# A change to a kernel

A Trainium2 kernel in Tile for eight cores. Each change is traced through the code before it is run; then its result is given, and at the end why.

## The inputs

From the reference program:

~~~python
D_MODEL = 2048
BATCH = 1
SEQ = 256
DEPTH = 1
HEAD_DIM = 128
N_HEADS_TOTAL = D_MODEL // HEAD_DIM
N_DIFF_HEADS = N_HEADS_TOTAL // 2
N_MOBA_HEADS = N_HEADS_TOTAL - N_DIFF_HEADS
DIFF_SUB = HEAD_DIM // 2
DIFF_W = N_DIFF_HEADS * HEAD_DIM
MOBA_W = N_MOBA_HEADS * HEAD_DIM
MIX_W = DIFF_W + MOBA_W
IN_COLS = 3 * DIFF_W + 3 * MOBA_W
ROPE_THETA = 500000.0
ROT_FRACTION = 4
MOBA_BLOCK = 256
MOBA_TOPK = 3
MOBA_Q_CHUNK = 32
DIFF_Q_CHUNK = 128
FFN_DIM = 5632
CONV_W = 3
LN_EPS = 1e-5
RMS_EPS = 1e-5
DEEPNORM_ALPHA = (2.0 * DEPTH) ** 0.25
DEEPNORM_BETA = (8.0 * DEPTH) ** -0.25
DIFF_SCALE = DIFF_SUB ** -0.5
MOBA_SCALE = HEAD_DIM ** -0.5
kernel_name = "hymba_diffattn_moba_convffn_deepnorm"
_drawn_inputs = setup_float32
def setup_float32(seed: int = 0) -> dict:
    key = jax.random.key(0)
    ks = jax.random.split(key, 16)
    f32 = jnp.float32
    x = jax.random.normal(ks[0], (BATCH, SEQ, D_MODEL), f32)
    w_in = jax.random.normal(ks[1], (DEPTH, D_MODEL, IN_COLS), f32) * D_MODEL ** -0.5
    col_scale = np.ones((IN_COLS,), np.float32)
    col_scale[2 * DIFF_W:3 * DIFF_W] = DEEPNORM_BETA
    col_scale[3 * DIFF_W + 2 * MOBA_W:] = DEEPNORM_BETA
    w_in = w_in * jnp.asarray(col_scale)
    lambda_q1 = jax.random.normal(ks[2], (DEPTH, DIFF_SUB), f32) * 0.1
    lambda_k1 = jax.random.normal(ks[3], (DEPTH, DIFF_SUB), f32) * 0.1
    lambda_q2 = jax.random.normal(ks[4], (DEPTH, DIFF_SUB), f32) * 0.1
    lambda_k2 = jax.random.normal(ks[5], (DEPTH, DIFF_SUB), f32) * 0.1
    subln_g = 1.0 + 0.02 * jax.random.normal(ks[6], (DEPTH, HEAD_DIM), f32)
    w_out = jax.random.normal(ks[7], (DEPTH, MIX_W, D_MODEL), f32) * (MIX_W ** -0.5 * DEEPNORM_BETA)
    ln1_g = 1.0 + 0.02 * jax.random.normal(ks[8], (DEPTH, D_MODEL), f32)
    ln1_b = 0.02 * jax.random.normal(ks[9], (DEPTH, D_MODEL), f32)
    w_up = jax.random.normal(ks[10], (DEPTH, D_MODEL, 2 * FFN_DIM), f32) * (D_MODEL ** -0.5 * DEEPNORM_BETA)
    conv_w = jax.random.normal(ks[11], (DEPTH, CONV_W, FFN_DIM), f32) * CONV_W ** -0.5
    conv_b = 0.02 * jax.random.normal(ks[12], (DEPTH, FFN_DIM), f32)
    w_down = jax.random.normal(ks[13], (DEPTH, FFN_DIM, D_MODEL), f32) * (FFN_DIM ** -0.5 * DEEPNORM_BETA)
    ln2_g = 1.0 + 0.02 * jax.random.normal(ks[14], (DEPTH, D_MODEL), f32)
    ln2_b = 0.02 * jax.random.normal(ks[15], (DEPTH, D_MODEL), f32)
    return {"x": x, "w_in": w_in, "lambda_q1": lambda_q1, "lambda_k1": lambda_k1,
            "lambda_q2": lambda_q2, "lambda_k2": lambda_k2, "subln_g": subln_g,
            "w_out": w_out, "ln1_g": ln1_g, "ln1_b": ln1_b, "w_up": w_up,
            "conv_w": conv_w, "conv_b": conv_b, "w_down": w_down,
            "ln2_g": ln2_g, "ln2_b": ln2_b}
def setup_float32(seed=0):
    import zlib
    import numpy as np
    out = dict(_drawn_inputs(seed))
    spreads = {}
    factors = {'lambda_k2': 6.342,
     'subln_g': 22.26,
     'ln1_g': 7.716,
     'ln1_b': 7.487,
     'conv_b': 8.0,
     'ln2_g': 7.737,
     'ln2_b': 7.666}
    for name, (base, spread) in spreads.items():
        noise = np.random.default_rng([zlib.crc32(name.encode()), seed]).standard_normal(out[name].shape)
        drawn = base * np.exp(spread * noise) if base else spread * noise
        out[name] = __import__('jax').numpy.asarray(drawn.astype(out[name].dtype))
    for name, factor in factors.items():
        out[name] = (out[name] * factor).astype(out[name].dtype)
    return out
def setup_inputs():
    return {k: jnp.asarray(v).astype(jnp.bfloat16) for k, v in setup_float32(0).items()}
~~~

## The kernel

This version passes the check below. Parts that the changes do not touch are left out, as marked.

~~~python
import math
import numpy as np
import ml_dtypes
import concourse.bass as bass
from concourse import mybir
AF = mybir.ActivationFunctionType
ALU = mybir.AluOpType
AX = mybir.AxisListType
BF = mybir.dt.bfloat16
F32 = mybir.dt.float32
D = 2048
S = 256
P = 128
NC = 8
FF = 5632
FFC = FF // NC
ALPHA = 2.0 ** 0.25
LAM_INIT = 0.8 - 0.6 * math.exp(0.0)
LN_EPS = 1e-5
RMS_EPS = 1e-5
EPS_A = LN_EPS / (ALPHA * ALPHA)
def input_shard_spec():
    full = ("core_a", "core_b", "hbm")
    return {
        "w_out": (None, None, full),
        "w_down": (None, None, full),
        "conv_w": (None, None, full),
        "conv_b": (None, full),
    }
def _tables():
    theta = 500000.0
    pos = np.arange(S, dtype=np.float64)
    C = np.ones((2, P, S)); Sn = np.zeros((2, P, S)); R = np.zeros((2, P, P))
# ... lines 34 to 56 left out
    cs = np.concatenate([C, Sn, fl], axis=2).astype(np.float32)
# ... lines 58 to 62 left out
def kernel(tc, ins, outs):
# ... lines 64 to 69 left out
    SYNC = mybir.DependencyInfo(mybir.DependencyClass.Sync, mybir.DependencyReason.DATA)
    with tc.sbuf_pool(name="wts", bufs=1) as wp, \
# ... lines 72 to 74 left out
        def bank(name, dt=F32, n=512):
            return pp.tile([P, n], dt, name=name, tag="bank")
        im = kp.tile([P, 2 * P], BF, name="im")
        nc.scalar.dma_start(out=im[:], in_=im_d[:, :])
        ident, mask = im[:, 0:P], im[:, P:2 * P]
        xs = [kp.tile([P, D], BF, name=f"xs{t}", tag=f"xs{t}") for t in range(2)]
        nc.scalar.dma_start(out=xs[0][:], in_=ins["x"][0, 0:P, :])
        nc.scalar.preload_act_table_set("natural_log_exp_and_others")
        vecs = kp.tile([32, P], BF, name="vecs")
        nc.gpsimd.memset(vecs[:], 0.0)
        lamv = kp.tile([P, 4, 64], BF, name="lamv")
        for i, n in enumerate(["lambda_q1", "lambda_k1", "lambda_q2", "lambda_k2"]):
            nc.gpsimd.dma_start(out=lamv[:, i, :], in_=ins[n][0, :].partition_broadcast(P))
        sub = kp.tile([P, 1], BF, name="sub")
# ... lines 89 to 98 left out
        win = [wp.tile([P, 16, 256], BF, name=f"win{s}", tag=f"win{s}") for s in range(3)]
        def load_win(s, h):
            return nc.sync.dma_start(
                out=win[s][:, 8 * h:8 * h + 8, :],
                in_=ins["w_in"][0, 1024 * h:1024 * h + 1024, bass.ds(wcol + s * 1024, 256)]
                .rearrange("(k p) c -> p k c", p=P))
        load_win(0, 0)
        load_win(0, 1)
        rt = kp.tile([P, P], BF, name="rt")
        nc.sync.dma_start(out=rt[:], in_=rt_d[bass.ds(typ, 1), :, :].rearrange("o p m -> p (o m)"))
        cs = kp.tile([P, 529], F32, name="cs")
# ... lines 110 to 116 left out
        xo = kp.tile([P, 2, 256], BF, name="xo")
# ... lines 118 to 123 left out
        def paced(dma, depth, after):
            stream.append(dma.ins)
            if len(stream) > depth:
                tc.add_manual_dep(dma.ins, stream[-1 - depth].name, SYNC, reason="keep the DMA queue short")
            if after is not None:
                tc.add_manual_dep(dma.ins, after.ins.name, SYNC, reason="leave the DMA queue to the exchange")
        wo = wp.tile([P, 16, 256], BF, name="wo")
        wu = [wp.tile([P, 16, 2, n], BF, name=f"wu{n}") for n in (256, 448)]
        wut = wp.tile([P, 16, P], BF, name="wut")
        wd = wp.tile([P, 5, NC, 256], BF, name="wd")
        wdt = wp.tile([P, 4, 256], BF, name="wdt")
        gb2 = kp.tile([P, 2, 256], BF, name="gb2")
# ... lines 136 to 141 left out
        for c0, w, kn in ((0, wu[0], 4), (256, wu[1], 2)):
# ... lines 143 to 153 left out
        for i, n in enumerate(("ln2_g", "ln2_b")):
            queue.append((gb2[:, i, :], ins[n][0, bass.ds(pid * 256, 256)].partition_broadcast(P), 2))
        def load(n, after=None):
            for _ in range(min(n, len(queue))):
                dst, src, depth = queue.pop(0)
                paced(nc.sync.dma_start(out=dst, in_=src), depth, after)
        load(8)
        idle = kp.tile([P, 256], BF, name="idle")
        nc.vector.memset(idle[:], 0.0)
        ones_rms = kp.tile([P, P], BF, name="ones_rms")
        nc.vector.memset(ones_rms[:], 1.0 / P)
        sel = kp.tile([P, 4], BF, name="sel")
# ... lines 166 to 168 left out
        selm = kp.tile([2 * NC, 2, P], F32, name="selm")
        nc.vector.tensor_copy(selm[:], fl[0:2 * NC, 6:8].unsqueeze(2).to_broadcast([2 * NC, 2, P]))
        one = kp.tile([P, 1], F32, name="one")
        nc.vector.memset(one[:], 1.0)
        eps_rms = kp.tile([P, 1], F32, name="eps_rms")
        nc.vector.memset(eps_rms[:], RMS_EPS)
        eps_ln = kp.tile([P, 1], F32, name="eps_ln")
        nc.vector.memset(eps_ln[:], EPS_A)
        T2 = range(2)
        o_all = [kp.tile([P, NC, 2, P], BF, name=f"o_all{t}") for t in T2]
        YW = (P + 2, P)
        y_all = [kp.tile([P, NC, 2, YW[t]], BF, name=f"y_all{t}") for t in T2]
        yg = [kp.tile([P, 2, YW[t]], BF, name=f"yg{t}") for t in T2]
        st_all = [kp.tile([2 * NC, P], F32, name=f"st_all{t}") for t in T2]
        a_all = [[kp.tile([P, NC, P], BF, name=f"a_all{t}_{i}") for i in range(5)] for t in T2]
        a_tl = [kp.tile([P, NC + 1, P], BF, name=f"a_tl{t}") for t in T2]
        bs_all = [kp.tile([P, NC, 6], F32, name=f"bs_all{t}") for t in T2]
        z_all = [kp.tile([P, NC, 256], BF, name=f"z_all{t}") for t in T2]
        shared = [b[:] for b in (*o_all, *y_all, *st_all, *a_all[0], *a_all[1], *a_tl, *bs_all, *z_all)]
        with tc.collective(replica_groups=groups, shared_outs=shared, sems=22) as cc:
            sems = list(cc.sems)
            def allgather(dst, src, sem, pat):
                inc = cc.remote_dma_broadcast_einops(dst, src, remote_sem=sem, repeat=pat)
                cc.wait_inc(sem, inc, acquire=[dst])
            xT = [kp.tile([P, 16, P], BF, name=f"xT{t}", tag=f"xT{t}") for t in T2]
            def transpose_x(t, q, cp):
                pt = bank("pt", BF, 512)
                for k in range(4):
                    nc.tensor.transpose(pt[:, k * P:(k + 1) * P],
                                        xs[t][:, (4 * q + k) * P:(4 * q + k + 1) * P], ident)
                cp(xT[t][:, 4 * q:4 * q + 4, :].rearrange("p k q -> p (k q)"), pt[:])
            def warm(n):
                ps = bank("warm", n=256)
                for _ in range(n):
                    nc.tensor.matmul(ps[:], lhsT=idle[:, 0:P], rhs=idle[:], start=True, stop=True)
            def proj(ps, t, s, k0=0, k1=16):
                for k in range(k0, k1):
                    for h in range(2):
                        nc.tensor.matmul(ps[:, h * P:(h + 1) * P], lhsT=win[s][:, k, h * P:(h + 1) * P],
                                         rhs=xT[t][:, k, :], start=(h == 0 and k == 0), stop=(h == 1 and k == 15))
            v_sb = kp.tile([P, 2, 256], BF, name="v_sb")
            def proj_v(t, v_ps=None, k0=0, k1=16):
                v_ps = v_ps or bank("v")
                for k in range(k0, k1):
                    nc.tensor.matmul(v_ps[:, 0:256], lhsT=xT[t][:, k, :], rhs=win[2][:, k, :],
                                     start=(k == 0), stop=(k == 15))
                return v_ps
            def copy_v(t, v_ps):
                nc.scalar.copy(v_sb[:, t, :], v_ps[:, 0:256])
            kT = kp.tile([P, 2, S], BF, name="kT")
            qm = [kp.tile([P, 2, 2, P], BF, name=f"qm{t}") for t in T2]
            def rot_mm(ps, cp=nc.scalar.copy):
                b = tp.tile([P, S], BF, name="b", tag="ba")
                cp(b[:], ps[:, 0:S])
                rot = bank("rot", n=S)
                def mm():
                    nc.tensor.matmul(rot[:], lhsT=rt[:], rhs=b[:], start=True, stop=True)
                    return rot
                return mm
            def rotate(ps, t, dst, rm):
                cb, sb = (c[:, t * P:(t + 1) * P].unsqueeze(1).to_broadcast([P, 2, P]) for c in (Ct, St))
                t1 = tp.tile([P, 2, P], F32, name="t1", tag="t1")
                nc.vector.tensor_tensor(t1[:], ps[:, 0:S].rearrange("p (h q) -> p h q", h=2), cb, ALU.mult)
                rot = rm()
                t2 = tp.tile([P, 2, P], F32, name="t2", tag="t2")
                nc.vector.tensor_tensor(t2[:], rot[:].rearrange("p (h q) -> p h q", h=2), sb, ALU.mult)
                nc.vector.tensor_tensor(dst, t1[:], t2[:], ALU.add)
            def rope_q(ps, t, rm):
                qr = tp.tile([P, 2, P], BF, name="qr", tag="qr")
                rotate(ps, t, qr[:], rm)
                def scale():
                    nc.vector.tensor_scalar(qm[t][:, 0, :, :], qr[:], fl[:, 0:1], None, ALU.mult)
                    nc.vector.tensor_scalar(qm[t][:, 1, :, :], qr[:], fl[:, 1:2], None, ALU.mult)
                return scale
            def rope_k(ps, t, rm):
                rotate(ps, t, kT[:, :, t * P:(t + 1) * P], rm)
            nlam = kp.tile([P, 1], F32, name="nlam")
            gvec = kp.tile([P, 1], F32, name="gvec")
            vt = kp.tile([P, 28], F32, name="vt_sb")
            def smalls():
                lp = kp.tile([P, 2, 64], F32, name="lp")
                nc.vector.tensor_tensor(lp[:, 0, :], lamv[:, 0, :], lamv[:, 1, :], ALU.mult)
                nc.vector.tensor_tensor(lp[:, 1, :], lamv[:, 2, :], lamv[:, 3, :], ALU.mult)
                ls = kp.tile([P, 2], F32, name="ls")
                nc.vector.tensor_reduce(ls[:], lp[:], AX.X, ALU.add)
                le = kp.tile([P, 2], F32, name="le")
                nc.scalar.activation(le[:], ls[:], AF.Exp)
                nc.vector.tensor_tensor(nlam[:], le[:, 0:1], le[:, 1:2], ALU.subtract)
                nc.vector.tensor_scalar(nlam[:], nlam[:], LAM_INIT, fl[:, 3:4], ALU.add, ALU.mult)
            def vectors():
                nc.vector.tensor_scalar(gvec[:], sub[:], fl[:, 4:5], fl[:, 5:6], ALU.mult, ALU.add)
            def vectors2():
                vt_ps = bank("vt", BF, 64)
                nc.tensor.transpose(vt_ps[:, 0:32], vecs[:], im[0:32, 0:32])
                nc.vector.tensor_copy(vt[:], vt_ps[:, 0:28])
                nc.vector.tensor_copy(yg[0][:, :, P:P + 2], vt[:, 0:4].rearrange("p (v c) -> p c v", v=2))
            class Att:
                def __init__(self, t):
                    self.t, self.kw, self.nb = t, P * (t + 1), t + 1
                    self.nm = tp.tile([P, 2, 2], F32, name="nm")
                    self.sm = tp.tile([P, 2, 2], F32, name="sm")
                    self.pr = tp.tile([P, 2, 2, S], BF, name="pr", tag="fa")
                    self.rc = tp.tile([P, 2, 2], F32, name="rc")
                    self.dg = tp.tile([P, 2, 2, P], BF, name="dg", tag="bb")
                    self.sc, self.scv = {}, {}
                def scores(self, hs):
                    t, kw = self.t, self.kw
                    sc = bank("sc")
                    scv = sc[:].rearrange("p (h j k) -> p h j k", h=len(hs), j=2)[:, :, :, 0:kw]
                    for hi, h in enumerate(hs):
                        for j in range(2):
                            o = scv[:, hi, j, :]
                            nc.tensor.matmul(o, lhsT=qm[t][:, j, h, :], rhs=kT[:, h, 0:kw], start=True, stop=False)
                            nc.tensor.matmul(o[:, t * P:kw], lhsT=ident, rhs=mask, start=False, stop=True)
                        self.sc[h] = scv[:, hi, :, :]
                    self.scv[hs] = scv
                def maxima(self, hs):
                    nc.vector.tensor_reduce(self.nm[:, hs[0]:hs[-1] + 1, :], self.scv[hs], AX.X, ALU.max, negate=True)
                def exps(self, hs, js=(0, 1)):
                    for h in hs:
                        for j in js:
                            nc.scalar.activation(self.pr[:, h, j, 0:self.kw], self.sc[h][:, j, :], AF.Exp,
                                                 bias=self.nm[:, h, j:j + 1], accum_out=self.sm[:, h, j:j + 1])
                def factors(self, hs):
                    h0, h1 = hs[0], hs[-1] + 1
                    rc = self.rc
                    nc.vector.reciprocal(rc[:, h0:h1, :], self.sm[:, h0:h1, :])
                    nc.vector.tensor_scalar(rc[:, h0:h1, 1:2], rc[:, h0:h1, 1:2], nlam[:], None, ALU.mult)
                    for h in hs:
                        for j in range(2):
                            if h == 1 and len(hs) == 2:
                                nc.scalar.mul(self.dg[:, h, j, :], ident, rc[:, h, j:j + 1])
                            else:
                                nc.vector.tensor_scalar(self.dg[:, h, j, :], ident, rc[:, h, j:j + 1], None, ALU.mult)
                def weights(self, h):
                    nb = self.nb
                    if h == 0:
                        self.at = tp.tile([P, 512], BF, name="at_sb", tag="t1")
                    at_ps = bank("at", n=nb * P)
                    for kb in range(nb):
                        c = h * nb + kb
                        for j in range(2):
                            nc.tensor.matmul(at_ps[:, kb * P:(kb + 1) * P],
                                             lhsT=self.pr[:, h, j, kb * P:(kb + 1) * P],
                                             rhs=self.dg[:, h, j, :], start=(j == 0), stop=(j == 1))
                    cp = nc.scalar.copy if self.t == 0 or h == 0 else nc.vector.tensor_copy
                    cp(self.at[:, h * nb * P:(h + 1) * nb * P], at_ps[:])
                def values(self):
                    nb = self.nb
                    self.o_ps = bank("o")
                    for h in range(2):
                        for kb in range(nb):
                            c = h * nb + kb
                            nc.tensor.matmul(self.o_ps[:, h * P:(h + 1) * P], lhsT=v_sb[:, kb, h * P:(h + 1) * P],
                                             rhs=self.at[:, c * P:(c + 1) * P], start=(kb == 0), stop=(kb == nb - 1))
                    self.sq = tp.tile([P, S], BF, name="sq", tag="sq")
                    nc.scalar.activation(self.sq[:], self.o_ps[:, 0:S], AF.Square)
                def mean_square(self):
                    nc.tensor.matmul(self.o_ps[:, S:2 * S], lhsT=ones_rms[:], rhs=self.sq[:], start=True, stop=True)
                def scale(self):
                    o_ps = self.o_ps
                    lnm = tp.tile([P, S], F32, name="lnm", tag="fa")
                    nc.scalar.activation(lnm[:], o_ps[:, S:2 * S], AF.Ln, bias=eps_rms[:])
                    rs = tp.tile([P, S], F32, name="rs", tag="bb")
                    self.rs_op = nc.scalar.activation(rs[:], lnm[:], AF.Exp, scale=fl[:, 2:3])
                    self.rs = rs
                def norm(self):
                    t, o_ps, rs = self.t, self.o_ps, self.rs
                    self.om = om = kp.tile([P, 2, P], BF, name=f"o_mine{t}")
                    nc.vector.scalar_tensor_tensor(om[:].rearrange("p h q -> p (h q)"), o_ps[:, 0:S], gvec[:], rs[:],
                                                   ALU.mult, ALU.mult)
                def send(self):
                    t = self.t
                    allgather(o_all[t][:], self.om[:], sems[t], "R p h f -> S p R h f")
            class OutProj:
                def __init__(self, t):
                    self.t, self.y_ps = t, [bank("y0", n=P), bank("y1", n=P)]
                    for c in range(2):
                        nc.tensor.matmul(self.y_ps[c][:], lhsT=xo[:, t, c * P:(c + 1) * P], rhs=ident,
                                         start=True, stop=False)
                def part(self, r0, r1):
                    for r in range(r0, r1):
                        for h in range(2):
                            for c in range(2):
                                nc.tensor.matmul(self.y_ps[c][:], lhsT=wo[:, 2 * r + h, c * P:(c + 1) * P],
                                                 rhs=o_all[self.t][:, r, h, :], start=False,
                                                 stop=(r == NC - 1 and h == 1))
                def copies(self):
                    t, y_ps = self.t, self.y_ps
                    y_m = y_mine[t]
                    ysq = tp.tile([P, 2, P], BF, name="ysq", tag="sq")
                    nc.vector.tensor_scalar(yg[t][:, 0, 0:P], y_ps[0][:], vt[:, 0:1], None, ALU.mult)
                    self.yg_op = nc.scalar.mul(yg[t][:, 1, 0:P], y_ps[1][:], vt[:, 1:2])
                    self.y_m, self.ysq = y_m, ysq
                def send(self):
                    t = self.t
                    allgather(y_all[t][:], yg[t][:], sems[2 + t], "R p c f -> S p R c f")
                def squares(self):
                    y_m, ysq, y_ps = self.y_m, self.ysq, self.y_ps
                    nc.vector.tensor_copy(y_m[:, 0, :], y_ps[0][:])
                    nc.scalar.activation(ysq[:, 1, :], y_ps[1][:], AF.Square)
                    nc.vector.tensor_copy(y_m[:, 1, :], y_ps[1][:])
                    nc.scalar.activation(ysq[:, 0, :], y_ps[0][:], AF.Square)
                def send_stats(self):
                    t, y_m, ysq = self.t, self.y_m, self.ysq
                    st_ps = bank("st")
                    for n, (i, c) in enumerate(((0, 0), (1, 1), (0, 1), (1, 0))):
                        nc.tensor.matmul(st_ps[0:2, 0:P], lhsT=sel[:, 2 * i:2 * i + 2], rhs=(y_m, ysq)[i][:, c, :],
                                         start=(n == 0), stop=(n == 3))
                    st_m = kp.tile([2, P], F32, name=f"st_mine{t}")
                    nc.scalar.copy(st_m[:], st_ps[0:2, 0:P])
                    allgather(st_all[t][:], st_m[:], sems[4 + t], "R p f -> S (R p) f")
            rows = kp.tile([P, 8, P], F32, name="rows", tag="xT0")
            rn = [rows[:, t, :] for t in T2]
            nmean = [rows[:, 2 + t, :] for t in T2]
            sdev = [rows[:, 4 + t, :] for t in T2]
            srows = kp.tile([P, 16, P], BF, name="srows", tag="xs0")
            srow = srows[0:14, 0:7, :]
            own = kp.tile([P, 16, P], BF, name="own", tag="xs1")
            hown = [own[:, 2 * t:2 * t + 2, :] for t in T2]
            y_mine = [own[:, 4 + 2 * t:6 + 2 * t, :] for t in T2]
            wT = [kp.tile([14, P], BF, name=f"wT{g}") for g in range(2)]
            def norm1(t):
                bc = bank("bc")
                for i in range(2):
                    nc.tensor.matmul(bc[:, i * P:(i + 1) * P], lhsT=selm[:, i, :], rhs=st_all[t][:],
                                     start=(i == 0), stop=(i == 1))
                mean, msq = bc[:, 0:P], bc[:, P:2 * P]
                var = tp.tile([P, P], F32, name="var", tag="gc")
                nc.scalar.activation(var[:], mean, AF.Square)
                nc.vector.tensor_tensor(var[:], msq, var[:], ALU.subtract)
                lv = tp.tile([P, P], F32, name="lv", tag="sl")
                nc.scalar.activation(lv[:], var[:], AF.Ln, bias=eps_ln[:])
                nc.scalar.activation(rn[t], lv[:], AF.Exp, scale=-0.5)
                n = P if t == 0 else 14
                sd = sdev[t][0:n, :]
                nc.scalar.activation(sd, lv[0:n, :], AF.Exp, scale=0.5)
                nc.vector.tensor_scalar(nmean[t], mean, -1.0, None, ALU.mult)
                if t == 1:
                    ms = tp.tile([14, P], F32, name="ms")
                    nc.vector.tensor_scalar(ms[:], mean[0:14, :], fl[0:14, 15:16], None, ALU.mult)
                    row = tp.tile([14, P], BF, name="row")
                    nc.vector.scalar_tensor_tensor(row[:], sd, fl[0:14, 16:17], ms[:], ALU.mult, ALU.add)
                    nc.gpsimd.tensor_tensor(srow[:], row[:].unsqueeze(1).to_broadcast([14, 7, P]),
                                            fl[0:14, 8:15].unsqueeze(2).to_broadcast([14, 7, P]), ALU.mult)
            def own_h(t, y_m):
                rb, nb = (b[t].unsqueeze(1).to_broadcast([P, 2, P]) for b in (rn, nmean))
                h1 = tp.tile([P, 2, P], F32, name="h1", tag="t2")
                nc.gpsimd.tensor_tensor(h1[:], y_m[:], nb, ALU.add)
                nc.gpsimd.tensor_tensor(h1[:], h1[:], rb, ALU.mult)
                for c in range(2):
                    nc.gpsimd.tensor_scalar(hown[t][:, c, :], h1[:, c, :], vt[:, c:c + 1], vt[:, 2 + c:3 + c],
                                            ALU.mult, ALU.add)
            gx = wp.tile([P, 6, 2 + S], F32, name="gx", tag="win1")
            wc = kp.tile([P, 2 * 11], F32, name="wc")
            spare = kp.tile([P, 8, P], F32, name="spare", tag="xT1")
            class Gate:
                def __init__(self, t, i, g_ap, v_ap):
                    self.t, self.i, self.n = t, i, P if i < 5 else 64
                    self.g_ap, self.v_ap = g_ap, v_ap
                    self.gc = tp.tile([P, P], F32, name="gc", tag="gc")
                    self.gr = tp.tile([P, P], F32, name="gr")
                def first(self):
                    t, i, n = self.t, self.i, self.n
                    if t == 0:
                        r, p0 = 2 * i, 0 if i < 5 else 64
                        fixes = [(spare[:, 4 + i % 2, :], self.g_ap, r, slice(0, n)),
                                 (spare[:, i % 4, :], self.v_ap, r + (i < 5), slice(p0, p0 + n))]
                        for x, u, r, a in fixes:
                            nc.vector.scalar_tensor_tensor(x[a, :], nmean[t][a, :], wc[a, 2 * r:2 * r + 1], u,
                                                           ALU.mult, ALU.add)
                        for x, u, r, a in fixes:
                            nc.vector.scalar_tensor_tensor(x[0:n, :], sdev[t][a, :], wc[a, 2 * r + 1:2 * r + 2], x[a, :],
                                                           ALU.mult, ALU.add)
                        self.g_ap, self.v_ap = fixes[0][0][0:n, :], fixes[1][0][0:n, :]
                    w, b = self.taps()
                    gt = gx[0:n, i, 2 + t * P:2 + t * P + P]
                    nc.vector.tensor_tensor(gt, self.g_ap, rn[t][0:n, :], ALU.mult)
                    nc.scalar.activation(self.gc[0:n, :], gt, AF.Identity, scale=w[2], bias=b)
                def taps(self):
                    i, n = self.i, self.n
                    if i < 5:
                        return [vt[0:n, 4 + 5 * j + i:5 + 5 * j + i] for j in range(3)], vt[0:n, 19 + i:20 + i]
                    return [vt[0:n, 24 + j:25 + j] for j in range(3)], vt[0:n, 27:28]
                def second(self):
                    t, i, n = self.t, self.i, self.n
                    gc, gr, (w, b) = self.gc[0:n, :], self.gr[0:n, :], self.taps()
                    for j in (1, 0):
                        nc.vector.scalar_tensor_tensor(gc, gx[0:n, i, t * P + j:t * P + j + P], w[j], gc,
                                                       ALU.mult, ALU.add)
                    nc.gpsimd.tensor_tensor(gr, gc, rn[t][0:n, :], ALU.mult)
                    sg = self.sg = tp.tile([P, P], F32, name="sg", tag="sl")
                    nc.scalar.activation(sg[0:n, :], gc, AF.Exp, scale=-1.0)
                    nc.scalar.activation(sg[0:n, :], sg[0:n, :], AF.Ln, bias=one[0:n, :])
                    nc.scalar.activation(sg[0:n, :], sg[0:n, :], AF.Exp, scale=-1.0)
                def third(self):
                    t, i, n, gr = self.t, self.i, self.n, self.gr[0:self.n, :]
                    nc.vector.tensor_tensor(gr, self.sg[0:n, :], gr, ALU.mult)
                    am = kp.tile([P, P], BF, name=f"a_mine{t}_{i}")
                    nc.vector.scalar_tensor_tensor(am[0:n, :], gr, 1.0 / ALPHA, self.v_ap, ALU.mult, ALU.mult)
                    sem = sems[6 + 6 * t + i]
                    if i < 5:
                        allgather(a_all[t][i][:], am[:], sem, "R p f -> S p R f")
                    else:
                        inc = cc.remote_dma_broadcast_einops(a_tl[t][0:64, 1:9, :], am[0:64, :], remote_sem=sem,
                                                             repeat="R p f -> S p R f")
                        inc += cc.remote_dma_broadcast_einops(a_tl[t][64:128, 0:8, :], am[0:64, :], remote_sem=sem,
                                                              repeat="R p f -> S p R f")
                        cc.wait_inc(sem, inc, acquire=[a_tl[t][:]])
            def gates(t, g, regs):
                cs = []
                for r in range(0, len(regs), 2):
                    if r == 6:
                        cs.append(Gate(t, 5, regs[6][0:64, :], regs[6][64:128, :]))
                    else:
                        cs.append(Gate(t, 2 * g + r // 2, regs[r], regs[r + 1]))
                n = len(cs)
                for s in range(n + 2):
                    if s < n:
                        cs[s].first()
                    if 1 <= s <= n:
                        cs[s - 1].second()
                    if s >= 2:
                        cs[s - 2].third()
                    yield
            def lhs(g, r, k):
                return wut[:, k, :] if r == 6 else wu[g][:, k, r % 2, (r // 2) * P:(r // 2 + 1) * P]
            def up(t, g, hooks={}):
                parts = ((2, 2), (2, 2, 3))[g] if t == 0 else ((4,), (4, 3))[g]
                regs, first, last, cols = [], set(), set(), []
                for n in parts:
                    ps = bank("gv")[:, 0:n * YW[t]].rearrange("p (r q) -> p r q", r=n)
                    first.add(len(regs))
                    regs += [ps[:, r, :] for r in range(n)]
                    last.add(len(regs) - 1)
                    cols.append(ps[:, :, P:])
                def mm(r, k):
                    nc.tensor.matmul(regs[r], lhsT=lhs(g, r, k), rhs=y_all[t][:, k // 2, k % 2, :],
                                     start=(k == 0 and r in first), stop=(k == 15 and t == 0 and r in last))
                nr = len(regs)
                done = 0
                for rs in ((0, 1, 2, 3), (4, 5)) if t == 1 and g == 1 else (range(min(nr, 6)),):
                    for k in range(16):
                        if rs[0] == 0:
                            hooks.get(k, lambda: None)()
                        for r in rs:
                            mm(r, k)
                    for r in range(6, nr) if rs[-1] == 5 else ():
                        for k in range(16):
                            mm(r, k)
                    if t == 0:
                        continue
                    r1 = nr if rs[-1] == 5 else rs[-1] + 1
                    for r in range(done, r1):
                        nc.tensor.matmul(regs[r], lhsT=wT[g][0:2 * nr, :], rhs=srow[0:2 * nr, r, :],
                                         start=False, stop=r in last)
                    done = r1
                if t == 0:
                    c0 = 8 * g
                    wb.append(tp.tile([P, 14], BF, name="wb"))
                    for n, src in zip(parts, cols):
                        nc.vector.tensor_copy(wc[:, c0:c0 + 2 * n].rearrange("p (r q) -> p r q", q=2), src)
                        nc.vector.tensor_copy(wb[g][:, c0 - 8 * g:c0 - 8 * g + 2 * n]
                                              .rearrange("p (r q) -> p r q", q=2), src)
                        c0 += 2 * n
                return [reg[:, 0:P] for reg in regs]
            wb = []
            def vector_rows(g):
                c = (8, 14)[g]
                wt_ps = bank("wt", BF, P)
                nc.tensor.transpose(wt_ps[0:c, 0:P], wb[g][:, 0:c], ident)
                nc.vector.tensor_copy(wT[g][0:c, :], wt_ps[0:c, 0:P])
            def pack_tail(k0, k1):
                for k in range(k0, k1, 4):
                    nc.gpsimd.tensor_copy(wut[:, k:k + 4, :].rearrange("p k (v c) -> p k v c", v=2),
                                          wu[1][:, k:k + 4, :, 384:448])
            def down(t):
                f_ps = bank("f")
                for c in range(2):
                    nc.tensor.matmul(f_ps[:, c * P:(c + 1) * P],
                                     lhsT=hown[t][:, c, :],
                                     rhs=ident, start=(c == 0), stop=False)
                for i in range(5):
                    for r in range(NC):
                        nc.tensor.matmul(f_ps[:, 0:256], lhsT=a_all[t][i][:, r, :], rhs=wd[:, i, r, :],
                                         start=False, stop=False)
                for r in range(4):
                    nc.tensor.matmul(f_ps[:, 0:256], lhsT=a_tl[t][:, 2 * r + 1, :], rhs=wdt[:, r, :],
                                     start=False, stop=(r == 3))
                return f_ps
            def ln2_stats(t, f_ps):
                bs = kp.tile([P, 6], F32, name=f"bs{t}")
                nc.vector.bn_stats(bs[:], f_ps[:, 0:256])
                allgather(bs_all[t][:], bs[:], sems[18 + t], "R p f -> S p R f")
            def ln2(t, f_ps):
                mv = tp.tile([P, 2], F32, name="mv")
                nc.vector.bn_aggr(mv[:], bs_all[t][:].rearrange("p r s -> p (r s)"))
                r2 = tp.tile([P, 1], F32, name="r2")
                nc.scalar.activation(mv[:, 1:2], mv[:, 1:2], AF.Ln, bias=eps_ln[:])
                nc.scalar.activation(r2[:], mv[:, 1:2], AF.Exp, scale=-0.5)
                zc = tp.tile([P, 256], F32, name="zc", tag="bb")
                nc.vector.scalar_tensor_tensor(zc[:], f_ps[:, 0:256], mv[:, 0:1], gb2[:, 0, :], ALU.subtract, ALU.mult)
                zm = kp.tile([P, 256], BF, name=f"z_mine{t}")
                nc.vector.scalar_tensor_tensor(zm[:], zc[:], r2[:], gb2[:, 1, :], ALU.mult, ALU.add)
                allgather(z_all[t][:], zm[:], sems[20 + t], "R p f -> S p R f")
                nc.sync.dma_start(out=outs[0][0, t * P:(t + 1) * P, :],
                                  in_=z_all[t][:].rearrange("p r c -> p (r c)"))
            order = {mybir.EngineType.PE, mybir.EngineType.DVE, mybir.EngineType.Activation, mybir.EngineType.Pool}
            with tc.manual_schedule(engines=order):
# ... lines 578 to 587 left out
                warm(8)
                k0 = bank("k0")
                proj(k0, 0, 1, 0, 8)
                warm(3)
                proj(k0, 0, 1, 8, 16)
                rm = rot_mm(k0)
                smalls()
                warm(2)
                rope_k(k0, 0, rm)
                A, B = Att(0), Att(1)
                for q in range(4):
# ... lines 599 to 608 left out
                proj(q1, 1, 0, 0, 4)
                v0 = proj_v(0, None, 0, 11)
                vectors()
                A.weights(0)
# ... lines 613 to 619 left out
                proj(q1, 1, 0, 12, 16)
                A.scale()
                load(6, A.rs_op)
                A.norm()
                A.send()
                rm = rot_mm(q1)
                vectors2()
                k1 = bank("k1")
                proj(k1, 1, 1, 0, 4)
                rope_q(q1, 1, rm)()
                proj(k1, 1, 1, 4, 16)
                rm = rot_mm(k1)
                v1 = proj_v(1, None, 0, 4)
                rope_k(k1, 1, rm)
                proj_v(1, v1, 4, 10)
                B.scores((0,))
                B.maxima((0,))
                O0 = OutProj(0)
                O0.part(0, 4)
                B.scores((1,))
                B.maxima((1,))
                O0.part(4, 8)
                B.exps((0,))
                B.factors((0,))
                B.exps((1,), (0,))
                O0.copies()
                load(100, O0.yg_op)
                O0.send()
                B.exps((1,), (1,))
                proj_v(1, v1, 10, 16)
                copy_v(1, v1)
                B.weights(0)
                B.factors((1,))
                O0.squares()
                B.weights(1)
                O0.send_stats()
                B.values()
                def rest_of_b():
                    B.mean_square()
                    B.scale()
                    B.norm()
                    B.send()
                    nc.gpsimd.memset(gx[:, :, 0:2], 0.0)
                u00 = up(0, 0, {2: rest_of_b, 10: lambda: norm1(0)})
                g00 = gates(0, 0, u00)
                next(g00)
                O1 = OutProj(1)
                O1.part(0, 8)
                O1.copies()
                O1.send()
                O1.squares()
                u01 = up(0, 1, {2: lambda: vector_rows(0), 3: O1.send_stats, 4: lambda: list(g00),
                                8: lambda: pack_tail(0, 12), 13: lambda: (pack_tail(12, 16), norm1(1))})
                own_h(0, O0.y_m)
                u10 = up(1, 0, {4: lambda: (vector_rows(1), list(gates(0, 1, u01)))})
                own_h(1, O1.y_m)
                list(gates(1, 0, u10))
                u11 = up(1, 1)
                f0 = down(0)
                list(gates(1, 1, u11))
                ln2_stats(0, f0)
                f1 = down(1)
                ln2(0, f0)
                ln2_stats(1, f1)
                ln2(1, f1)
~~~

## The check

Each version is built for the chip and then run in the instruction-level simulator with its race detector on. The run must end, and the outputs must be finite and agree with the reference within bounds. A version can fail by a data race, a semaphore race, a deadlock, NaN or inf, wrong values, a read of memory that it has not written, or a refusal by the build. The simulator fills memory that was never written with NaN and refuses most reads of bytes that still belong to an earlier tile. Tile gives a tile its slot at its first write; tiles of one tag take their slots in the order in which the code first writes them, while other ready work may be reordered; a deadlock over slots is found when the kernel is built. The race detector takes semaphore waits and drains, with what follows from them, as order. Queue order serves between TensorE's matmuls and transposes, except in the row-tile case below; on another engine it does not order a compute instruction's write after an earlier compute instruction's read, whatever the distance. It also counts as data races, when nothing orders them, two engines on one PSUM bank and 32-partition quadrant, reads included; two matmuls from different row tiles of one tiling mode into one bank and quadrant; and two Pool instructions in which different Q7 cores both read or both write the same 16 partitions, the cores being counted from each operand's start partition. A wait on an engine's compute instruction covers its earlier compute instructions. Most reads of SBUF or PSUM bytes last written under another tensor's name are refused, padding included.

## Change 1, to the kernel above

~~~diff
--- before.py
+++ after.py
@@ -245,6 +245,8 @@
             nlam = kp.tile([P, 1], F32, name="nlam")
             gvec = kp.tile([P, 1], F32, name="gvec")
             vt = kp.tile([P, 28], F32, name="vt_sb")
+            wsum = kp.tile([P, 6], F32, name="wsum")
+            cbias = kp.tile([P, 2, 6], F32, name="cbias")
             def smalls():
                 lp = kp.tile([P, 2, 64], F32, name="lp")
                 nc.vector.tensor_tensor(lp[:, 0, :], lamv[:, 0, :], lamv[:, 1, :], ALU.mult)
@@ -262,6 +264,9 @@
                 nc.tensor.transpose(vt_ps[:, 0:32], vecs[:], im[0:32, 0:32])
                 nc.vector.tensor_copy(vt[:], vt_ps[:, 0:28])
                 nc.vector.tensor_copy(yg[0][:, :, P:P + 2], vt[:, 0:4].rearrange("p (v c) -> p c v", v=2))
+                for o, k0, k1, k2, n in ((0, 4, 9, 14, 5), (5, 24, 25, 26, 1)):
+                    nc.vector.tensor_tensor(wsum[:, o:o + n], vt[:, k0:k0 + n], vt[:, k1:k1 + n], ALU.add)
+                    nc.vector.tensor_tensor(wsum[:, o:o + n], wsum[:, o:o + n], vt[:, k2:k2 + n], ALU.add)
             class Att:
                 def __init__(self, t):
                     self.t, self.kw, self.nb = t, P * (t + 1), t + 1
@@ -423,33 +428,35 @@
             wc = kp.tile([P, 2 * 11], F32, name="wc")
             spare = kp.tile([P, 8, P], F32, name="spare", tag="xT1")
             class Gate:
-                def __init__(self, t, i, g_ap, v_ap):
+                def __init__(self, t, i, g_ap, v_ap, tanh):
+                    self.tanh = tanh
                     self.t, self.i, self.n = t, i, P if i < 5 else 64
                     self.g_ap, self.v_ap = g_ap, v_ap
                     self.gc = tp.tile([P, P], F32, name="gc", tag="gc")
                     self.gr = tp.tile([P, P], F32, name="gr")
                 def first(self):
                     t, i, n = self.t, self.i, self.n
+                    (w, b), g_ap = self.taps(), self.g_ap
                     if t == 0:
                         r, p0 = 2 * i, 0 if i < 5 else 64
-                        fixes = [(spare[:, 4 + i % 2, :], self.g_ap, r, slice(0, n)),
-                                 (spare[:, i % 4, :], self.v_ap, r + (i < 5), slice(p0, p0 + n))]
-                        for x, u, r, a in fixes:
-                            nc.vector.scalar_tensor_tensor(x[a, :], nmean[t][a, :], wc[a, 2 * r:2 * r + 1], u,
-                                                           ALU.mult, ALU.add)
-                        for x, u, r, a in fixes:
-                            nc.vector.scalar_tensor_tensor(x[0:n, :], sdev[t][a, :], wc[a, 2 * r + 1:2 * r + 2], x[a, :],
-                                                           ALU.mult, ALU.add)
-                        self.g_ap, self.v_ap = fixes[0][0][0:n, :], fixes[1][0][0:n, :]
-                    w, b = self.taps()
+                        a, v = slice(p0, p0 + n), r + (i < 5)
+                        x, y = spare[:, 4 + i % 2, :], spare[:, i % 4, :]
+                        nc.vector.scalar_tensor_tensor(x[0:n, :], nmean[t][0:n, :], wc[0:n, 2 * r:2 * r + 1], g_ap,
+                                                       ALU.mult, ALU.add)
+                        z = spare[:, 6 + i % 2, :]
+                        nc.scalar.mul(z[a, :], nmean[t][a, :], wc[a, 2 * v:2 * v + 1])
+                        nc.gpsimd.tensor_scalar(y[a, :], sdev[t][a, :], wc[a, 2 * v + 1:2 * v + 2], None, ALU.mult)
+                        nc.gpsimd.tensor_tensor(y[a, :], y[a, :], z[a, :], ALU.add)
+                        nc.vector.tensor_tensor(y[0:n, :], y[a, :], self.v_ap, ALU.add)
+                        g_ap, self.v_ap = x[0:n, :], y[0:n, :]
                     gt = gx[0:n, i, 2 + t * P:2 + t * P + P]
-                    nc.vector.tensor_tensor(gt, self.g_ap, rn[t][0:n, :], ALU.mult)
+                    nc.vector.tensor_tensor(gt, g_ap, rn[t][0:n, :], ALU.mult)
                     nc.scalar.activation(self.gc[0:n, :], gt, AF.Identity, scale=w[2], bias=b)
                 def taps(self):
                     i, n = self.i, self.n
                     if i < 5:
-                        return [vt[0:n, 4 + 5 * j + i:5 + 5 * j + i] for j in range(3)], vt[0:n, 19 + i:20 + i]
-                    return [vt[0:n, 24 + j:25 + j] for j in range(3)], vt[0:n, 27:28]
+                        return [vt[0:n, 4 + 5 * j + i:5 + 5 * j + i] for j in range(3)], cbias[0:n, 0, i:i + 1]
+                    return [vt[0:n, 24 + j:25 + j] for j in range(3)], cbias[0:n, 0, 5:6]
                 def second(self):
                     t, i, n = self.t, self.i, self.n
                     gc, gr, (w, b) = self.gc[0:n, :], self.gr[0:n, :], self.taps()
@@ -458,14 +465,21 @@
                                                        ALU.mult, ALU.add)
                     nc.gpsimd.tensor_tensor(gr, gc, rn[t][0:n, :], ALU.mult)
                     sg = self.sg = tp.tile([P, P], F32, name="sg", tag="sl")
+                    if self.tanh:
+                        nc.scalar.activation(sg[0:n, :], gc, AF.Tanh, scale=0.5)
+                        return
                     nc.scalar.activation(sg[0:n, :], gc, AF.Exp, scale=-1.0)
                     nc.scalar.activation(sg[0:n, :], sg[0:n, :], AF.Ln, bias=one[0:n, :])
                     nc.scalar.activation(sg[0:n, :], sg[0:n, :], AF.Exp, scale=-1.0)
                 def third(self):
                     t, i, n, gr = self.t, self.i, self.n, self.gr[0:self.n, :]
-                    nc.vector.tensor_tensor(gr, self.sg[0:n, :], gr, ALU.mult)
                     am = kp.tile([P, P], BF, name=f"a_mine{t}_{i}")
-                    nc.vector.scalar_tensor_tensor(am[0:n, :], gr, 1.0 / ALPHA, self.v_ap, ALU.mult, ALU.mult)
+                    if self.tanh:
+                        nc.vector.scalar_tensor_tensor(gr, self.sg[0:n, :], 1.0, gr, ALU.add, ALU.mult)
+                    else:
+                        nc.vector.tensor_tensor(gr, self.sg[0:n, :], gr, ALU.mult)
+                    nc.vector.scalar_tensor_tensor(am[0:n, :], gr, (0.5 if self.tanh else 1.0) / ALPHA, self.v_ap,
+                                                   ALU.mult, ALU.mult)
                     sem = sems[6 + 6 * t + i]
                     if i < 5:
                         allgather(a_all[t][i][:], am[:], sem, "R p f -> S p R f")
@@ -475,13 +489,13 @@
                         inc += cc.remote_dma_broadcast_einops(a_tl[t][64:128, 0:8, :], am[0:64, :], remote_sem=sem,
                                                               repeat="R p f -> S p R f")
                         cc.wait_inc(sem, inc, acquire=[a_tl[t][:]])
-            def gates(t, g, regs):
+            def gates(t, g, regs, tanh=True):
                 cs = []
                 for r in range(0, len(regs), 2):
                     if r == 6:
-                        cs.append(Gate(t, 5, regs[6][0:64, :], regs[6][64:128, :]))
+                        cs.append(Gate(t, 5, regs[6][0:64, :], regs[6][64:128, :], tanh))
                     else:
-                        cs.append(Gate(t, 2 * g + r // 2, regs[r], regs[r + 1]))
+                        cs.append(Gate(t, 2 * g + r // 2, regs[r], regs[r + 1], tanh))
                 n = len(cs)
                 for s in range(n + 2):
                     if s < n:
@@ -526,11 +540,24 @@
                 if t == 0:
                     c0 = 8 * g
                     wb.append(tp.tile([P, 14], BF, name="wb"))
+                    nc.gpsimd.memset(wb[g][:], 0.0)
                     for n, src in zip(parts, cols):
                         nc.vector.tensor_copy(wc[:, c0:c0 + 2 * n].rearrange("p (r q) -> p r q", q=2), src)
-                        nc.vector.tensor_copy(wb[g][:, c0 - 8 * g:c0 - 8 * g + 2 * n]
-                                              .rearrange("p (r q) -> p r q", q=2), src)
                         c0 += 2 * n
+                    c0, n = 8 * g, 2 * nr
+                    nc.vector.tensor_copy(wb[g][:, 0:n:2], wc[:, c0:c0 + n:2])
+                    nc.vector.tensor_copy(wb[g][:, 3:n:4], wc[:, c0 + 3:c0 + n:4])
+                    chunks = [(slice(0, P), slice(2 * g, 2 * g + nr // 2), slice(c0 + 1, c0 + 4 * (nr // 2), 4), nr // 2)]
+                    if g == 1:
+                        nc.vector.tensor_copy(wb[g][64:128, 13:14], wc[64:128, 21:22])
+                        chunks.append((slice(0, 64), slice(5, 6), slice(21, 22), 1))
+                    for p, i, c, m in chunks:
+                        bw = wc[p, c]
+                        nc.vector.tensor_tensor(cbias[p, 1, i], bw, wsum[p, i], ALU.mult)
+                        cb = vt[p, 27:28] if i.start == 5 else vt[p, 19 + i.start:19 + i.stop]
+                        nc.vector.tensor_tensor(cbias[p, 0, i], cbias[p, 1, i], cb, ALU.add)
+                        nc.vector.tensor_scalar(gx[p, i, 0:2], bw.unsqueeze(2).to_broadcast([p.stop, m, 2]), -1.0, None,
+                                                ALU.mult)
                 return [reg[:, 0:P] for reg in regs]
             wb = []
             def vector_rows(g):
@@ -556,6 +583,8 @@
                     nc.tensor.matmul(f_ps[:, 0:256], lhsT=a_tl[t][:, 2 * r + 1, :], rhs=wdt[:, r, :],
                                      start=False, stop=(r == 3))
                 return f_ps
+            expo = kp.tile([P, 1], F32, name="expo")
+            nc.vector.memset(expo[:], -0.5)
             def ln2_stats(t, f_ps):
                 bs = kp.tile([P, 6], F32, name=f"bs{t}")
                 nc.vector.bn_stats(bs[:], f_ps[:, 0:256])
@@ -564,8 +593,8 @@
                 mv = tp.tile([P, 2], F32, name="mv")
                 nc.vector.bn_aggr(mv[:], bs_all[t][:].rearrange("p r s -> p (r s)"))
                 r2 = tp.tile([P, 1], F32, name="r2")
-                nc.scalar.activation(mv[:, 1:2], mv[:, 1:2], AF.Ln, bias=eps_ln[:])
-                nc.scalar.activation(r2[:], mv[:, 1:2], AF.Exp, scale=-0.5)
+                nc.vector.tensor_scalar(mv[:, 1:2], mv[:, 1:2], EPS_A, None, ALU.add)
+                nc.gpsimd.tensor_tensor(r2[:], mv[:, 1:2], expo[:], ALU.pow)
                 zc = tp.tile([P, 256], F32, name="zc", tag="bb")
                 nc.vector.scalar_tensor_tensor(zc[:], f_ps[:, 0:256], mv[:, 0:1], gb2[:, 0, :], ALU.subtract, ALU.mult)
                 zm = kp.tile([P, 256], BF, name=f"z_mine{t}")
@@ -659,9 +688,9 @@
                     B.scale()
                     B.norm()
                     B.send()
-                    nc.gpsimd.memset(gx[:, :, 0:2], 0.0)
                 u00 = up(0, 0, {2: rest_of_b, 10: lambda: norm1(0)})
-                g00 = gates(0, 0, u00)
+                g00 = gates(0, 0, u00, False)
+                own_h(0, O0.y_m)
                 next(g00)
                 O1 = OutProj(1)
                 O1.part(0, 8)
@@ -670,15 +699,20 @@
                 O1.squares()
                 u01 = up(0, 1, {2: lambda: vector_rows(0), 3: O1.send_stats, 4: lambda: list(g00),
                                 8: lambda: pack_tail(0, 12), 13: lambda: (pack_tail(12, 16), norm1(1))})
-                own_h(0, O0.y_m)
+                own_h(1, O1.y_m)
                 u10 = up(1, 0, {4: lambda: (vector_rows(1), list(gates(0, 1, u01)))})
-                own_h(1, O1.y_m)
                 list(gates(1, 0, u10))
                 u11 = up(1, 1)
+                g11 = gates(1, 1, u11)
+                next(g11)
+                next(g11)
                 f0 = down(0)
-                list(gates(1, 1, u11))
+                next(g11)
+                next(g11)
                 ln2_stats(0, f0)
+                next(g11)
+                next(g11)
+                ln2(0, f0)
                 f1 = down(1)
-                ln2(0, f0)
                 ln2_stats(1, f1)
                 ln2(1, f1)
~~~

### Trace

1. The diff, in order.
 - New kp tiles `wsum` [128,6] and `cbias` [128,2,6], both F32 (24 and 48 bytes per partition).
 - `vectors2` fills `wsum` from `vt`.
 - `Gate` gains `tanh`. `first` for t == 0 is split over DVE, ACT and Pool, and uses `spare` slots 6 and 7 as `z`. `taps` returns `cbias` as the bias.
 - `second` and `third` get a Tanh branch.
 - `up` zeroes `wb` on Pool, fills parts of it from `wc`, and writes `cbias` and `gx[..., 0:2]`.
 - `ln2` uses Pool `ALU.pow` with a new `expo` tile.
 - The `gx` memset goes. Both `own_h` calls move up, gates(1,1) is interleaved with `down(0)`, and `ln2(0)` moves before `down(1)`.

2. `wsum`: is every column written before it is read? For (0,4,9,14,5), columns 0..4 get vt[4+i]+vt[9+i]+vt[14+i], which are the three taps of chunk i. For (5,24,25,26,1), column 5 gets the tail taps. `vectors2` runs before `up(0,0)`, so all six are there.

3. Indices in `up`, t == 0. For g=0: nr=4, c0=0, n=8. The even copy moves 4 columns; `3:8:4` gives 3 and 7. The chunk takes i 0:2 and c `slice(1, 8, 4)`, which is 1 and 5, m=2. For g=1: nr=7, c0=8, n=14. The even copy takes 8..20 (7 columns); `wb` 3, 7, 11 take `wc` 11, 15, 19. The chunk takes i 2:5 and c 9, 13, 17, m=3. The tail takes partitions 0:64, i=5, column 21; `wb[64:128, 13]` takes `wc[64:128, 21]`. Shapes agree. The columns not copied are zero from `nc.gpsimd.memset(wb[g][:], 0.0)`, so `vector_rows` reads only written bytes.

4. Arithmetic. `wc[2r]` is W·g and `wc[2r+1]` is W·b, because yg[0]'s last two columns hold gain and bias. The gate now leaves W·b out of `gt`. The convolution must then add bw·(w0+w1+w2) + b, which is `cbias[p, 0, i]`, and the padding must be -bw so that bw + padding is zero. That is what `gx[p, i, 0:2]` receives. For t=1 the zero columns of `wb` drop bw from gate regions and keep it for value regions; the tail keeps it on 64:128 only. The fl masks in `_tables` are left out. For Tanh, sigmoid = 0.5(1+tanh(x/2)), and `third` does (sg+1)·gr with 0.5/ALPHA. Values match.

5. With the `gx` memset gone, does anything read unwritten padding? Chunks 0..4 are written on 128 partitions and chunk 5 on 0:64. `second` reads `gx[0:n, i, ...]` with n=64 for i=5, so every byte read has a writer under the name `gx`. The tag win1 was last read by `proj(k1, 1, 1, 4, 16)`, which the code issues before.

6. `spare` slots. x uses 4+i%2, y uses i%4, z uses 6+i%2: eight slots, indices 0..7. i=5 takes y slot 1, whose earlier value was read by `third` of gate 1 in g00. Tile sees that overlap and orders it.

7. Moved calls. `own_h(0)` needs rn[0] and nmean[0] from norm1(0) (hook 10 of u00) and O0.y_m: both precede. `own_h(1)` needs norm1(1) (hook 13 of u01) and O1.y_m: both precede. g11 has four gates, so six yields; six `next` calls run all of it before `down(1)`. `down(0)` waits only for t=0 gathers, all sent earlier, so no cycle across cores appears.

8. ACT tables: the Trainium skill's ScalarE page lists tanh with exp; whether the preloaded set holds it is not said. A load before each activation that needs one is the compiler's work, so this costs time at most. `ALU.pow` on Pool: the Trainium skill does not say whether it is allowed, so no verdict rests on it. `expo` is written by a DVE memset before use.

9. New Pool operands: do any start away from partition 0? In `first`, `a, v = slice(p0, p0 + n), r + (i < 5)`. For i=5, p0=64, so `nc.gpsimd.tensor_scalar(y[a, :], sdev[t][a, :], ...)` and the following `tensor_tensor` work on partitions 64:128. Counted from the operand's start, core 0 takes 64..79 there. In a 128-partition Pool instruction core 4 takes 64..79. All printed Pool compute operands of the earlier kernel start at 0, so this is new. The check counts two Pool instructions whose different cores both read or both write the same 16 partitions as a race, unless ordered.

10. Pool compute order in gates(0,1), gates 2, 3, 4, 5: ts2 tt2 | ts3 tt3, gr2 | ts4 tt4, gr3 | ts5 tt5, gr4 | gr5.
 - ts4 against ts5: gr3 waits for gc3 from DVE `second(3)`. That is after DVE's y add of gate 4, which waited for tt4. So ts4 and tt4 are done before ts5.
 - tt5 against gr4: gr4 waits for DVE `second(4)`, after the y add of gate 5, which waits for tt5. Ordered.
 - gr3 against ts5: gr3 reads gc and rn and writes gr on 0:128. ts5 reads sdev and `wc[64:128, 21:22]` and writes y on 64:128. What does ts5 wait for? `wc` comes from DVE at the end of u01, y slot 1 from third(1) in g00, and sdev from norm1(0): all older than gr3. DVE's reader of gr3 is `third(3)`, which the code issues after first(5). Nothing ts5 needs follows gr3's end.

11. Could tt5's wait on `z` help? ACT writes slot 7 after tt3 read it (gate 3), which covers Pool only to tt3. ACT's preceding work is gc4 and Tanh of gate 3, neither of which waits for gr3. So gr3 is unordered against both ts5 and tt5. The Trainium skill's GPSIMD page says consecutive Pool instructions are no barrier between cores: a core starts N+1 when its own share of N is done. Core 0 may thus be on 64..79 for ts5 while core 4 is still on 64..79 for gr3. The bytes differ, but the stated rule is over partitions.

12. Weighing: indices, values, padding and lifetimes close. Pool `pow` stays open without evidence either way. The pair gr3 / ts5 meets the check's Pool rule with no wait between, on every schedule that keeps the code's order of Pool. The forecast is a data race at the tail gate of t=0, with doubt left over whether Tile adds a wait of its own there.

Verdict before the run: it fails with a data race (chance of passing: 30 in 100).

### Result

The version passed the check.

## Why change 1 passed

A near version was refused by the build:

~~~text
ValueError: I-830: Engine Pool is invalid for TensorScalarPtr instruction. Must be DVE. A scalar_tensor_tensor runs only on the Vector engine (DVE), and the compiler refuses the program. Use nc.vector.scalar_tensor_tensor
~~~

From that version to this one:

~~~diff
--- before.py
+++ after.py
@@ -444,8 +444,9 @@
                         nc.vector.scalar_tensor_tensor(x[0:n, :], nmean[t][0:n, :], wc[0:n, 2 * r:2 * r + 1], g_ap,
                                                        ALU.mult, ALU.add)
-                        nc.gpsimd.scalar_tensor_tensor(y[a, :], nmean[t][a, :], wc[a, 2 * v:2 * v + 1], self.v_ap,
-                                                ALU.mult, ALU.add)
-                        nc.gpsimd.scalar_tensor_tensor(y[0:n, :], sdev[t][a, :], wc[a, 2 * v + 1:2 * v + 2], y[a, :],
-                                                ALU.mult, ALU.add)
+                        z = spare[:, 6 + i % 2, :]
+                        nc.scalar.mul(z[a, :], nmean[t][a, :], wc[a, 2 * v:2 * v + 1])
+                        nc.gpsimd.tensor_scalar(y[a, :], sdev[t][a, :], wc[a, 2 * v + 1:2 * v + 2], None, ALU.mult)
+                        nc.gpsimd.tensor_tensor(y[a, :], y[a, :], z[a, :], ALU.add)
+                        nc.vector.tensor_tensor(y[0:n, :], y[a, :], self.v_ap, ALU.add)
                         g_ap, self.v_ap = x[0:n, :], y[0:n, :]
                     gt = gx[0:n, i, 2 + t * P:2 + t * P + P]
@@ -583,4 +584,6 @@
                                      start=False, stop=(r == 3))
                 return f_ps
+            expo = kp.tile([P, 1], F32, name="expo")
+            nc.vector.memset(expo[:], -0.5)
             def ln2_stats(t, f_ps):
                 bs = kp.tile([P, 6], F32, name=f"bs{t}")
@@ -591,5 +594,6 @@
                 nc.vector.bn_aggr(mv[:], bs_all[t][:].rearrange("p r s -> p (r s)"))
                 r2 = tp.tile([P, 1], F32, name="r2")
-                nc.gpsimd.tensor_scalar(r2[:], mv[:, 1:2], EPS_A, -0.5, ALU.add, ALU.pow)
+                nc.vector.tensor_scalar(mv[:, 1:2], mv[:, 1:2], EPS_A, None, ALU.add)
+                nc.gpsimd.tensor_tensor(r2[:], mv[:, 1:2], expo[:], ALU.pow)
                 zc = tp.tile([P, 256], F32, name="zc", tag="bb")
                 nc.vector.scalar_tensor_tensor(zc[:], f_ps[:, 0:256], mv[:, 0:1], gb2[:, 0, :], ALU.subtract, ALU.mult)
~~~

The place nearest to breaking is the t == 0 value path in `Gate.first`. The near version had two `nc.gpsimd.scalar_tensor_tensor`, the first with `self.v_ap`, a slice of a PSUM bank. Message I-830 supplies the deciding rule: that instruction runs only on DVE. The Trainium skill adds that Pool has no PSUM access, which the first of the two also broke, though the message does not name it.

This version has neither. ACT makes `z`, Pool runs a `tensor_scalar` and a `tensor_tensor` on SBUF only, and `nc.vector.tensor_tensor(y[0:n, :], y[a, :], self.v_ap, ALU.add)` reads the PSUM on DVE, with one SBUF and one PSUM input. The Pool `ALU.pow` in `ln2` was built too; whether the near version's form was legal is not shown.

The tail's start at partition 64 changes the Q7 cores. Gates 4 and 5 both read `sdev[0]` there through different cores. Gate 3's `gr` product waits for DVE `second(3)`, which follows gate 4's `y` add and so gate 4's Pool work: that pair is ordered. For gate 3's `gr` against gate 5's `tensor_scalar` the printed lines show no wait. They share no bytes, but the stated rule is over partitions; a wait added by Tile likely explains the silence, though the pass does not show it.

On a chip. No chip run of this version is shown, and a pass in the simulator leaves that open.

The trace in hindsight. Step 12's forecast was false. It rests on step 11, and the part of that step that likely fails is the missing wait, since its reading of the rule is the stated one. Step 11 found that gate 3's `gr` product and `nc.gpsimd.tensor_scalar(y[a, :], sdev[t][a, :], ...)` share no bytes ("The bytes differ, but the stated rule is over partitions"), and took that rule as stated. But it took the absence of a printed data dependency as the absence of any wait, although Tile generates the semaphores. Step 12 then called it a fault on every schedule that keeps Pool's order, though it kept a doubt about a wait from Tile.

What could be settled from print is the nearest pair with common bytes: gates 4 and 5 both read `sdev[0]` on 64:128. Step 10 had already ordered it through the `y` add and `second(3)`, without naming those shared reads.

Step 8 left `pow` open fairly. Beyond `pow`, no step visited the engine choice as a risk: step 9 looked at Pool operands only for start partitions, never noting that `self.v_ap` is PSUM and is read by DVE alone.

To carry over. When elementwise work moves to Pool, check each instruction form and each operand's memory first. Where a Pool operand starts at partition 64, look for pairs in which different cores touch the same 16 partitions, and trace their waits before forecasting a race.
